# A change to a kernel

A Trainium2 kernel in Tile. Each change is traced through the code before it is run; then its result is given, and at the end why.

## The inputs

From the reference program:

~~~python
D_MODEL = 1024
BATCH = 1
SEQ = 256
DEPTH = 2
N_MIXERS = 2
N_MLSTM = (DEPTH + 1) // 2
N_HGRN = DEPTH // 2
CHUNK = 64
M_HEADS = 8
M_DV = D_MODEL // M_HEADS
M_DQK = M_DV // 2
M_QK = M_HEADS * M_DQK
M_V = M_HEADS * M_DV
M_PROJ = 2 * M_QK + 2 * M_V + 2 * M_HEADS
CONV_K = 4
IGATE_CAP = 15.0
HG_EXPAND = 128
HG_HEADS = D_MODEL // HG_EXPAND
HG_DK = HG_EXPAND
HG_DV = D_MODEL // HG_HEADS
HG_PROJ = 2 * HG_HEADS * HG_DK + 2 * D_MODEL
D_FF = 2816
N_EXPERTS = 8
TOP_K = 2
D_FF_EXPERT = D_FF // 2
EPS = 1e-6
NEG = -1e30
F_FLOOR = 1e-30
DEPTH_2 = 1
MEM_LEN = 256
MOBA_HEADS = 8
MOBA_HEAD_DIM = 64
MOBA_BLOCK = 256
MOBA_TOPK = 3
FOX_HEADS = 8
FOX_HEAD_DIM = 64
MEM_HEADS = 4
MEM_HEAD_DIM = 128
Q_BLOCK = 128
ROPE_THETA = 500000.0
ROPE_FRACTION_DIV = 4
N_BRANCHES = 3
D_FF_2 = ((-((-8 * D_MODEL) // 3)) + 255) // 256 * 256
NORM_EPS = 1e-6
MOBA_WIDTH = MOBA_HEADS * MOBA_HEAD_DIM
FOX_WIDTH = FOX_HEADS * FOX_HEAD_DIM
MEM_WIDTH = MEM_HEADS * MEM_HEAD_DIM
def setup_inputs(seed=0):
    out = dict(first_inputs(seed))
    for name, value in second_inputs(seed + 1).items():
        if name != "x":
            out[name + "_2"] = value
    return out
def setup_inputs(seed=0):
    import zlib
    import numpy as np
    out = dict(_drawn_inputs(seed))
    spreads = {}
    factors = {'norm1_w': 3.685,
     'norm2_w': 2.859,
     'm_i_bias': 8.0,
     'm_conv_b': 8.0,
     'm_norm_w': 6.537,
     'h_norm_w': 4.588,
     'g_q_moba_2': 4.199,
     'g_k_moba_2': 5.651,
     'g_q_fox_2': 4.697,
     'g_k_fox_2': 4.615,
     'g_q_mem_2': 8.0,
     'g_k_mem_2': 8.0,
     'g_mem_2': 5.847,
     'b_forget_2': 32.272}
    for name, (base, spread) in spreads.items():
        noise = np.random.default_rng([zlib.crc32(name.encode()), seed]).standard_normal(out[name].shape)
        drawn = base * np.exp(spread * noise) if base else spread * noise
        out[name] = jnp.asarray(drawn.astype(out[name].dtype))
    for name, factor in factors.items():
        out[name] = (out[name] * factor).astype(out[name].dtype)
    return out
~~~

## The kernel

This version passes the check below. Parts that the changes do not touch are left out, as marked.

~~~python
from collections import deque
from contextlib import ExitStack, contextmanager
import numpy as np
import concourse.bacc as bacc
import concourse.bass as bass
import concourse.tile as tile
from concourse import mybir
from concourse.bass_utils import run_bass_kernel_spmd
F32 = mybir.dt.float32
F32R = mybir.dt.float32r
BF16 = mybir.dt.bfloat16
I32 = mybir.dt.int32
U32 = mybir.dt.uint32
AF = mybir.ActivationFunctionType
ALU = mybir.AluOpType
AX = mybir.AxisListType
P = 128
S = 256
D = 1024
DC = D // P
EPS = 1e-6
WHOLE = {0, 1, 2, 12}
FF = 2816
NE = 8
FFE = 1408
BIG = 1e30
TINY = 2.0 ** -60
def _cols(v):
    v = np.asarray(v).reshape(-1, P)
    return np.ascontiguousarray(v.T)
def _padcol(v):
    out = np.zeros((P, 1), np.float32)
    out[: v.shape[0], 0] = v
    return out
def _constants():
# ... lines 36 to 51 left out
    for n in range(7):
        L = 1 << n
# ... lines 54 to 75 left out
_CST, _CSTOFF = _constants()
def _vectors(i):
    parts = {
# ... lines 79 to 93 left out
        "gq_fox": _cols(np.tile(i["g_q_fox_2"][0], 2)),
        "gk_fox": _cols(np.tile(i["g_k_fox_2"][0], 2)),
# ... lines 96 to 105 left out
    return np.ascontiguousarray(np.concatenate(list(parts.values()), axis=1)), off
def _by_chunk(w):
    return np.ascontiguousarray(np.asarray(w).reshape(DC, P, -1).transpose(1, 0, 2).reshape(P, -1))
def _gate_weights(w):
    out = np.zeros((D, 40), np.float32)
    out[:, 0:8] = w[:, 3072:3080]
    out[:, 32:40] = w[:, 3080:3088]
    return _by_chunk(out)
def _transposed(x):
    return np.ascontiguousarray(np.asarray(x).reshape(S, DC, P).transpose(2, 1, 0).reshape(P, DC * S))
class Kernel:
    def __init__(self, ctx, tc, a, voff, out, tap=None):
# ... lines 118 to 120 left out
        pool = lambda name, **k: ctx.enter_context(tc.tile_pool(name=name, bufs=1, **k))
        self.cp = pool("const")
# ... lines 123 to 128 left out
        self.tiles, self.wide = 0, False
# ... lines 130 to 132 left out
    def t(self, pool, shape, tag, bufs=1, dt=F32):
        self.uid += 1
        return pool.tile(shape, dt, tag=tag, name=f"{tag}_{self.uid}", bufs=bufs)
    def bank(self, tag="ps"):
        return self.t(self.pp, [P, 512], tag, 4)
    def mm(self, out, l, r, start):
        self.nc.tensor.matmul(out, l, r, start=start, stop=True, skip_group_check=True)
    def mm3(self, out, l, r, start):
        self.mm(out, l[0], r[0], start)
        if len(l) == 1:
            return
        self.mm(out, l[0], r[1], False)
        self.mm(out, l[1], r[0], False)
    def act(self, out, in_, f, **k):
        return self.nc.scalar.activation(out, in_, f, **k)
    def stt(self, out, in0, scalar, in1, op0, op1):
        return self.nc.vector.scalar_tensor_tensor(out, in0=in0, scalar=scalar, in1=in1, op0=op0, op1=op1)
    def tt(self, out, a, b, op):
        return self.nc.vector.tensor_tensor(out, a, b, op=op)
    def ts(self, out, a, s1, op0, s2=None, op1=None):
        if op1 is None:
            self.nc.vector.tensor_scalar(out, a, s1, None, op0=op0)
        else:
            self.nc.vector.tensor_scalar(out, a, s1, s2, op0=op0, op1=op1)
    def split(self, hi, lo, src):
        return self.act(hi, src, AF.Copy), self.tt(lo, src, hi.bitcast(F32), ALU.subtract)
    def raw(self, src, tag="raw"):
        t = self.t(self.wp, list(src.shape), tag, self.raws[tag])
        self.nc.sync.dma_start(t, src)
        return t
    def tiles_t(self, w, c0, n=512, nk=DC):
        wv = w.rearrange("(k p) n -> p k n", p=P)
        return [wv[:, k0 : k0 + 4, c0 : c0 + n] for k0 in range(0, nk, 4)]
# ... lines 166 to 168 left out
        def ffn(wg, wu, wd, n):
            late = []
            for c0 in range(0, n, 512):
                m = min(512, n - c0)
                yield from t(wg, c0, m) + t(wu, c0, m) + late
                wv = wd.rearrange("(f p) n -> p f n", p=P)
                late = [wv[:, f : min(f + 2, (c0 + m) // P), :] for f in range(c0 // P, (c0 + m) // P, 2)]
            yield from late
        def columns(name, *starts):
            for c0 in starts:
                yield from t(a[name], c0)
# ... lines 180 to 194 left out
    def load(self):
        src = next(self.plan, None)
        if src is not None:
            self.tiles += 1
            self.loaded.append(self.raw(src, "raw2" if self.wide and self.tiles % 3 == 0 else "raw"))
        return src is not None
    def prepare(self, n):
        while len(self.ready) < n and (self.loaded or self.load()):
            self.ready.append(self.parts(self.loaded.popleft()))
    def weights(self, ahead=True):
        self.prepare(1)
        hl = self.ready.popleft()
        if ahead:
            self.prepare(self.depth)
        return hl
    @contextmanager
    def behind(self, *instructions):
        with ExitStack() as es:
            for ins in instructions:
                es.enter_context(self.tc.issue_after(ins))
            yield
    def held(self):
        return self.behind(*(self.hold.pop() if self.hold else ()))
    def parts(self, raw):
        self.taken += 1
        if self.taken - 1 in WHOLE:
            return (raw,)
        with self.held():
            return self.parts_of(raw)
    def parts_of(self, raw):
        shape = list(raw.shape)
        hi = self.t(self.wp, shape, "whi", 3, F32R)
        lo = self.t(self.wp, shape, "wlo", 3, F32R)
        n = shape[1]
        step = max(1, n // 2)
        for k in range(0, n, step):
            self.split(hi[:, k : k + step, :], lo[:, k : k + step, :], raw[:, k : k + step, :])
        return hi, lo
    def cst(self, name):
        g, o, n = _CSTOFF[name]
        return self.csts[g][:, o : o + n]
    def load_cst(self, pool, g):
        src = self.a[f"cst_{g}"]
        self.csts[g] = self.t(pool, list(src.shape), f"cst_{g}")
        self.nc.scalar.dma_start(self.csts[g], src)
    def vec(self, name, lo=0, n=None):
        o, w = self.voff[name]
        return self.vect[:, o + lo : o + lo + (n or w - lo)]
# ... lines 243 to 257 left out
    def like(self, hl, act, k):
        return [x[:, k, :] for x in act] if len(hl) == 2 else (self.full[:, k, :],)
# ... lines 260 to 265 left out
            def product(k, cb):
                return (
                    banks[cb // 2][:, cb % 2, :],
                    [x[:, k, cb * P : (cb + 1) * P] for x in hl],
                    self.like(hl, act, k0 + k),
                    k0 + k == 0 and cb % 2 == 0,
                )
# ... lines 273 to 312 left out
    def mean_rsqrt(self, pool, sums, n, tag):
        v = self.t(pool, list(sums.shape), tag + "v", 2)
        self.ts(v, sums, 1.0 / n, ALU.mult, EPS, ALU.add)
        return self.rsqrt(pool, v, tag)
    def spread(self, out, col, start):
        self.mm(out, col.to_broadcast([P, P]), self.cst("ident"), start)
    def token_sums(self, out, sq, start, by=None):
        by = self.cst("ones")[:, 0:1] if by is None else by
        for tt in range(2):
            self.mm(out[:, tt, :], sq[:, tt * P : (tt + 1) * P], by, start and tt == 0)
    def stat_begin(self, tag="ps", second=None, together=6):
        self.second, self.together = second, together
        self.st = self.bank(tag)[:, 0 : 2 if second is None else 4].rearrange("p (a b) -> p a b", a=2)
        self.stn = 0
    def stat_add(self, chunk, c=0):
        self.square(chunk, c)()
    def square(self, chunk, c=0):
        n, self.stn = self.stn, self.stn + 1
        together, by = (self.together, None) if self.second is None else (1, self.second[:, c, :])
        sq = self.t(self.tp, [P, S], "sq", 4)
        self.act(sq, chunk, AF.Square)
        if n < together:
            if n > 0:
                self.last_add = self.nc.gpsimd.tensor_tensor(sq, self.squares, sq, op=ALU.add).ins
            self.squares = sq
            if n < together - 1:
                return lambda: None
        return lambda: self.token_sums(self.st, sq, n == together - 1, by)
    def stat_end(self):
        return self.stat_spread(self.stat_tokens())
    def stat_tokens(self):
        n = 1 if self.second is None else 2
        v = self.t(self.tp, [P, 2, n], f"st{n}v", 2)
        self.ts(v[:, :, 0], self.st[:, :, 0], 1.0 / D, ALU.mult, EPS, ALU.add)
        if n == 2:
            self.ts(v[:, :, 1], v[:, :, 0], EPS, ALU.mult)
            self.stt(v[:, :, 1], self.st[:, :, 1], 1.0 / D, v[:, :, 1], ALU.mult, ALU.add)
        return self.rsqrt(self.tp, v, f"st{n}")
    def stat_spread(self, r):
        n = r.shape[2]
        ps = self.bank()[:, : n * S].rearrange("p (a s) -> p a s", a=n)
        for i in reversed(range(n)):
            for tt in range(2):
                self.spread(ps[:, i, tt * P : (tt + 1) * P], r[:, tt, i : i + 1], i == n - 1 and tt == 0)
        return ps[:, 0, :] if n == 1 else ps
    def act_tiles(self):
        return [self.t(self.cp, [P, DC, S], "act_hi", 1, F32R), self.t(self.cp, [P, DC, S], "act_lo", 1, F32R)]
# ... lines 360 to 375 left out
    def scaled(self, x, g, tiles=None):
        hi, lo = tiles or self.act_tiles()
        for c in range(DC):
            self.act(hi[:, c, :], x[:, c, :], AF.Copy, scale=g[:, c : c + 1])
            last = self.stt(lo[:, c, :], x[:, c, :], g[:, c : c + 1], hi[:, c, :].bitcast(F32), ALU.mult, ALU.subtract)
        self.last_normed = [last.ins]
        self.hold = [] if tiles else [[last.ins]] * 3
        return hi, lo
    def held_factor(self, ps):
        r = self.t(self.rest, [P, S], "factor")
        self.act(r, ps, AF.Copy)
        return r
    def ada_tile(self, layer, j, tag="raw2"):
        w = self.t(self.wp, [P, 2, D], tag, self.raws[tag])
        self.nc.sync.dma_start(w, self.a["ada_w"][layer, 2 * j : 2 * j + 2].rearrange("c p k -> p c k"))
        o = layer * 48 + 2 * j
        with self.held():
            for i in range(2):
                last = self.nc.vector.scalar_tensor_tensor(
                    w[:, i, :], in0=w[:, i, :], scalar=1.0, in1=self.cond, op0=ALU.mult, op1=ALU.mult,
                    accum_out=self.mod[:, o + i : o + i + 1],
                )
            self.tt(self.mod[:, o : o + 2], self.mod[:, o : o + 2], self.vec("ada_b", o, 2), ALU.add)
        return last.ins
    def ada_until(self, n):
        while self.ada_now < n:
            self.ada_tile(self.ada_now // 24, self.ada_now % 24)
            self.ada_now += 1
    def ada_step(self, amount):
        self.ada_owed += amount
        while self.ada_owed >= 1:
            self.ada_owed -= 1
            self.ada_until(min(self.ada_now + 1, 48))
# ... lines 409 to 413 left out
        def normed(chunks):
            for c in chunks:
                t = self.t(self.tp, [P, S], "sq", 4)
                self.stt(t, x[:, c, :], g[:, c : c + 1], r, ALU.mult, ALU.mult)
                self.act(self.full[:, c, :], t, AF.Identity, bias=shift[:, c : c + 1])
# ... lines 419 to 437 left out
    def mod_part(self, layer, i):
        o = layer * 48 + i * 8
        return self.mod[:, o : o + 8]
    def gain(self, layer, i, w):
        g = self.t(self.cp, [P, 8], f"gain{layer}{i}", 1)
        self.stt(g, self.mod_part(layer, i), 1.0, w, ALU.add, ALU.mult)
        return g
    def resid(self, ps, c, gate):
        chunk = self.x[:, c, :]
        if gate is None:
            resid = self.tt(chunk, ps, chunk, ALU.add)
        else:
            resid = self.stt(chunk, ps, gate[:, c : c + 1], chunk, ALU.mult, ALU.add)
        self.last_resid = resid.ins
        return self.square(chunk)
    def out_proj(self, act, gate, between=None):
        self.stat_begin()
        self.depth = 2
        for g in range(2):
            self.proj_t(act, between=between, ends=lambda banks, cb: self.resid(banks[cb // 2][:, cb % 2, :], 4 * g + cb, gate))
    def ffn(self, act, gate=None, between=None, factor=None):
        groups = [(c, min(512, FF - c)) for c in range(0, FF, 512)]
        down = [None]
        def do_down(hs, c0, first):
            if down[0] is None:
                down[0] = [self.bank("ps").rearrange("p (a s) -> p a s", a=2) for _ in range(4)]
            for i in range(0, len(hs), 2):
                f = c0 // P + i
                hl = self.weights(f + 2 < FF // P or gate is None)
                def product(j, cb):
                    return (
                        down[0][cb // 2][:, cb % 2, :],
                        [x[:, j, cb * P : (cb + 1) * P] for x in hl],
                        hs[i + j],
                        first and i + j == 0 and cb % 2 == 0,
                    )
# ... lines 474 to 481 left out
                if f + 2 == FF // P:
                    order.sort(key=lambda x: x[1])
                for n, x in enumerate(order):
                    self.mm3(*product(*x))
                    if between and n % 4 == 3:
                        between(0.25)
        with self.tc.tile_pool(name="ffn", bufs=1) as pool:
            pend = None
            for gi, (c0, n) in enumerate(groups):
                bg = self.proj_t(act, n, between=between)
                if factor and gi == 0:
# ... lines 493 to 495 left out
                for b in range(n // 256):
# ... lines 497 to 502 left out
                    else:
                        both = r.unsqueeze(1).to_broadcast([P, 2, S])
                        sv = sg.rearrange("p (a s) -> p a s", a=2)
                        self.tt(sv, bg[b], both, ALU.mult)
                        self.act(sg, sg, AF.Silu)
                        self.tt(sv, sv, both, ALU.mult)
                    self.tt(h, sg, bu[b].rearrange("p a s -> p (a s)"), ALU.mult)
                    self.split(hh.rearrange("p a s -> p (a s)"), hl.rearrange("p a s -> p (a s)"), h)
                    hs += [(hh[:, i, :], hl[:, i, :]) for i in range(2)]
                if pend is not None:
                    do_down(*pend)
                pend = (hs, c0, gi == 0)
            do_down(*pend)
        return down[0]
    def setup(self):
        nc, a = self.nc, self.a
        self.vect = self.t(self.cp, list(a["vecs"].shape), "vecs")
        nc.sync.dma_start(self.vect, a["vecs"])
        self.csts = {}
        self.load_cst(self.cp, "base")
        self.eps = self.t(self.cp, [P, 1], "eps")
        nc.gpsimd.memset(self.eps, EPS)
        self.one = self.t(self.cp, [P, S], "one")
        nc.gpsimd.memset(self.one, 1.0)
        self.identr = self.t(self.cp, [P, P], "identr", 1, F32R)
        nc.vector.tensor_copy(self.identr, self.cst("ident"))
        self.mod = self.t(self.cp, [P, 96], "mod")
    def conditions(self, pool):
        self.cond = self.t(pool, [P, D], "cond")
        for half in range(2):
            ps = self.bank()
            for i in range(4):
                self.spread(ps[:, i * P : (i + 1) * P], self.vec("c", half * 4 + i, 1), i == 0)
            self.act(self.cond[:, half * 512 : (half + 1) * 512], ps, AF.Silu)
    def load_small(self, pool, name, plain=False):
        src = self.a[name]
        n = src.shape[1] // DC
        w = self.t(pool, [P, DC * n], name)
        self.nc.scalar.dma_start(w, src)
        if plain:
            return (w.rearrange("p (k n) -> p k n", k=DC),)
        hl = [self.t(pool, [P, DC, n], name + x, 1, F32R) for x in "hl"]
        with self.behind(*self.last_normed):
            self.split(*[x.rearrange("p k n -> p (k n)") for x in hl], w)
        return hl
    def small(self, out, hl, act):
        for k in range(DC):
            self.mm3(out, [x[:, k, :] for x in hl], self.like(hl, act, k), k == 0)
    def head_norm(self, pool, banks, heads, dst, scale, gain=None, by=None):
        nc = self.nc
        hd = 512 // heads
        ss = self.t(pool, [P, 2, heads], f"ss{heads}", 2)
        for tt in range(2):
            sq = self.t(self.tp, [P, 512], "sg", 2)
            self.act(sq, banks[tt], AF.Square, scale=1.0 if by is None else by[:, tt, :])
            nc.vector.tensor_reduce(ss[:, tt, :], sq.rearrange("p (h d) -> p h d", h=heads), axis=AX.X, op=ALU.add)
        r = self.mean_rsqrt(pool, ss, hd, f"r{heads}")
        if by is not None:
            self.tt(r, r, by.to_broadcast([P, 2, heads]), ALU.mult)
        for tt in range(2):
            y = self.t(self.tp, [P, 512], "h", 2)
            yv = y.rearrange("p (h d) -> p h d", h=heads)
            self.tt(yv, banks[tt].rearrange("p (h d) -> p h d", h=heads), r[:, tt, :].unsqueeze(2).to_broadcast([P, heads, hd]), ALU.mult)
            if gain is not None:
                self.tt(yv, yv, gain.unsqueeze(1).to_broadcast([P, heads, hd]), ALU.mult)
                tab = lambda n: self.cst(n)[:, tt * 8 : tt * 8 + 8].unsqueeze(1).to_broadcast([P, heads, 8])
                a, b, c, d = (self.t(pool, [P, heads, 8], n) for n in ("ra", "rb", "rc", "rd"))
                x1, x2 = yv[:, :, 0:8], yv[:, :, 8:16]
                self.tt(a, x1, tab("cos"), ALU.mult)
                self.tt(b, x2, tab("sin"), ALU.mult)
                self.tt(c, x2, tab("cos"), ALU.mult)
                self.tt(d, x1, tab("sin"), ALU.mult)
                self.tt(x1, a, b, ALU.subtract)
                self.tt(x2, c, d, ALU.add)
            ps = self.bank()
            for c in range(4):
                nc.tensor.transpose(ps[:, c * P : (c + 1) * P], y[:, c * P : (c + 1) * P], self.cst("ident"))
            self.act(dst[:, :, tt * P : (tt + 1) * P], ps.rearrange("p (c t) -> p c t", c=4), AF.Copy, scale=scale)
    def run(self):
# ... lines 582 to 585 left out
        with tc.tile_pool(name="cond", bufs=1) as pool:
# ... lines 587 to 591 left out
            with tc.tile_pool(name="mlstm", bufs=1) as mlstm:
# ... lines 593 to 609 left out
            with tc.tile_pool(name="hgrn", bufs=1) as hgrn:
                act = self.normed(x, self.stat_end(), self.gain(1, 1, self.vec("n1", 8, 8)), self.mod_part(1, 0))
                act = self.hgrn(hgrn, act)
            self.ada_until(48)
        self.wide = False
        with tc.tile_pool(name="moe", bufs=1) as pool:
            kv = self.ctx.enter_context(tc.tile_pool(name="memkv", bufs=1, side="right"))
# ... lines 617 to 622 left out
            self.moe(pool, act, mem)
        self.wide = False
        self.tap("x4", x)
        self.rest = self.ctx.enter_context(tc.tile_pool(name="rest", bufs=1, side="right"))
# ... lines 627 to 641 left out
    def memory_norm(self, pool):
        m = self.raw(self.a["memT"].rearrange("p (c s) -> p c s", c=DC))
        self.stat_begin()
        for c in range(DC):
            self.stat_add(m[:, c, :])
        tiles = [self.t(pool, [P, DC, S], n, 1, F32R) for n in ("yeh", "yel")]
        return self.scaled(m, self.vec("g_mem"), tiles), self.stat_tokens()
    def memory(self, pool, act, by):
        self.head_norm(pool, self.proj_tok(act), 4, self.mk, self.vec("gk_mem"), by=by)
        for tt, bank in enumerate(self.proj_tok(act)):
            self.act(self.mv[:, tt, :], bank, AF.Copy, scale=by[:, tt, :])
    def log_sigmoid(self, pool, f, tag):
        e = self.t(pool, [8, S], tag + "e")
        out = self.t(pool, [8, S], tag + "o")
        self.stt(e, f, -1.0, f, ALU.mult, ALU.max)
        self.act(e, e, AF.Exp, scale=-1.0)
        self.act(e, e, AF.Ln, bias=self.one[:8, 0:1])
        self.stt(out, f, 0.0, e, ALU.min, ALU.subtract)
        return out
    def running_sum(self, out, in_):
        n = in_.shape[0]
        self.nc.vector.tensor_tensor_scan(out, self.one[:n, :], in_, 0.0, op0=ALU.mult, op1=ALU.add)
    def mlstm(self, pool, act):
        nc, a = self.nc, self.a
        self.load_cst(pool, "mlstm")
        gate_w = self.load_small(pool, "gate_w", True)
        q = self.t(pool, [P, 4, S], "q")
        k = self.t(pool, [P, 4, S], "k")
        v = self.t(pool, [P, 2, D], "v")
        so = self.t(pool, [P, DC, S], "so")
        num = self.t(pool, [P, DC, S], "num")
        step = lambda f: self.ada_step(f * 1)
        def convolved(g, dst):
            for b, bank in enumerate(self.proj_t(act, between=step if g else None)):
                for j in range(2):
                    cb = g * 4 + b * 2 + j
                    y = self.t(pool, [P, S], "conv", 2)
                    src = bank[:, j, :]
                    tap = lambda n: self.vec("conv_w", n * 8 + cb, 1)
                    self.act(y, src, AF.Identity, scale=tap(3), bias=self.vec("conv_b", cb, 1))
                    for n in range(3):
                        d = 3 - n
                        self.stt(y[:, d:], src[:, : S - d], tap(n), y[:, d:], ALU.mult, ALU.add)
                    self.act(dst[:, b * 2 + j, :], y, AF.Silu)
        convolved(0, q)
        gp = self.bank()
        self.small(gp[:40, :S], gate_w, act)
        row = lambda tag: self.t(pool, [8, S], tag)
        li, fp, bsum, u, mrun, floor = (row(n) for n in ("li", "fp", "bsum", "u", "mrun", "floor"))
        self.ts(li, gp[0:8, :S], self.vec("i_bias")[:8, :], ALU.add)
        nc.vector.tensor_copy(fp, gp[32:40, :S])
        self.ts(fp, fp, self.vec("f_bias")[:8, :], ALU.add)
        self.act(li, li, AF.Tanh, scale=1.0 / 15.0)
        lf = self.log_sigmoid(pool, fp, "lf")
        self.running_sum(bsum, lf)
        self.stt(u, li, 15.0, bsum, ALU.mult, ALU.subtract)
        nc.vector.tensor_tensor_scan(mrun, u, u, 0.0, op0=ALU.max, op1=ALU.max)
        self.tt(floor, bsum, mrun, ALU.add)
        self.act(floor, floor, AF.Exp, scale=-1.0)
        cols = self.t(pool, [P, 2, 2, 8], "cols")
        cps = self.bank()
        for n, src in enumerate((u, floor)):
            for sc in range(2):
                o = n * 16 + sc * 8
                nc.tensor.transpose(cps[:, o : o + 8], src[:, sc * P : (sc + 1) * P], self.cst("ident")[:8, :8])
        nc.vector.tensor_copy(cols.rearrange("p a b c -> p (a b c)"), cps[:, :32])
        low = self.cst("low")
        decay = []
        for h in range(8):
            pm = self.bank()
            self.mm(pm[:, :S], self.cst("ident")[:8, h : h + 1].to_broadcast([8, P]), mrun, True)
            e = self.t(pool, [P, 384], "e", 8)
            self.stt(e[:, 0:S], pm[:, :S], cols[:, 0, 0, h : h + 1], low, ALU.subtract, ALU.max)
            self.stt(e[:, S:384], pm[:, P:S], cols[:, 0, 1, h : h + 1], low[:, :P], ALU.subtract, ALU.max)
            self.act(e, e, AF.Exp, scale=-1.0)
            decay.append(e)
        convolved(1, k)
        for g in range(2):
            for tt, bank in enumerate(self.proj_tok(act, between=step)):
                self.act(v[:, tt, g * 512 : (g + 1) * 512], bank, AF.Copy)
        sums = self.bank()[:, :32].rearrange("p (n a h) -> p n a h", n=2, a=2)
        for h in range(8):
            c, o = h // 2, (h % 2) * 64
            qh, kh = q[o : o + 64, c, :], k[o : o + 64, c, :]
            ps = self.bank()
            self.mm(ps[:, 0:S], kh[:, 0:P], qh, True)
            self.mm(ps[:, S : S + P], kh[:, P:S], qh[:, P:S], False)
            p = self.t(pool, [P, 384], "p", 2)
            self.stt(p, ps[:, :384], 0.125, decay[h], ALU.mult, ALU.mult)
            pn = self.bank()
            vh = v[:, :, h * P : (h + 1) * P]
            self.mm(pn[:, :S], vh[:, 0, :], p[:, :S], True)
            self.mm(pn[:, P:S], vh[:, 1, :], p[:, S:384], False)
            self.token_sums(sums[:, 0, :, h : h + 1], p[:, :S], h == 0)
            self.mm(sums[:, 0, 1, h : h + 1], p[:, S:384], self.cst("ones")[:, 0:1], False)
            sq = self.t(self.tp, [P, S], "sq", 4)
            self.act(sq, pn[:, :S], AF.Square)
            self.token_sums(sums[:, 1, :, h : h + 1], sq, False)
            last = self.act(num[:, h, :], pn[:, :S], AF.Copy, scale=self.vec("m_norm", h, 1))
        def gates(g):
            banks = self.proj_t(act, between=step)
            with self.tc.issue_after(last.ins):
                for b, bank in enumerate(banks):
                    self.act(so[:, g * 4 + b * 2 : g * 4 + b * 2 + 2, :], bank, AF.Sigmoid)
        gates(0)
        den, ms, den2 = (self.t(pool, [P, 2, 8], n) for n in ("den", "ms", "den2"))
        self.tt(den2, sums[:, 0], cols[:, 1], ALU.max)
        self.stt(den, sums[:, 0], -1.0, den2, ALU.mult, ALU.max)
        self.stt(den2, den, EPS, den, ALU.mult, ALU.mult)
        self.stt(ms, sums[:, 1], 1.0 / P, den2, ALU.mult, ALU.add)
# ... lines 752 to 760 left out
        for c in range(0, DC, 2):
            sl = slice(c, c + 2)
            self.tt(num[:, sl, :], num[:, sl, :], so[:, sl, :], ALU.mult)
            self.split(hi[:, sl, :], lo[:, sl, :], num[:, sl, :])
        self.full = num
        return hi, lo
    def lower_bounds(self):
        self.lb, gam, inv, self.oml = (self.t(self.cp, [P, 8], n) for n in ("lb", "gam", "inv", "oml"))
        self.tt(gam, self.vec("lb"), self.vec("lb"), ALU.subtract)
        self.act(gam, gam, AF.Exp)
        self.nc.vector.reciprocal(inv, gam)
        self.tt(gam, gam, inv, ALU.mult)
        self.tt(self.lb, gam, gam, ALU.subtract)
        self.ts(self.oml, self.lb, -1.0, ALU.mult, 1.0, ALU.add)
    def hgrn(self, pool, act):
        nc, a = self.nc, self.a
# ... lines 777 to 783 left out
        def forgets(g):
# ... lines 785 to 805 left out
            return k, bc
        def queries(between=None):
            q = self.t(pool, [P, 4, S], "q", 2)
            for b, bank in enumerate(self.proj_t(act, between=between)):
                self.act(q[:, 2 * b : 2 * b + 2, :], bank, AF.Silu)
            return q
        def scores(q, k, bc, at, cr):
# ... lines 813 to 820 left out
            for n in range(8):
                L = 1 << n
# ... lines 823 to 879 left out
        def tiles():
            return self.t(pool, [P, 4, 2, P], "aT", 2), self.t(pool, [P, 4, P], "cross")
# ... lines 882 to 884 left out
        def step(amount):
            self.ada_step(amount)
            owed[0] += 2.25 * amount
            while owed[0] >= 1 and todo:
                owed[0] -= 1
                if next(todo[0], "end") == "end":
                    todo.popleft()
# ... lines 892 to 920 left out
        for tt in range(2):
            nc.tensor.transpose(lgp[:, S + tt * 8 : S + tt * 8 + 8], lgt[:, tt * P : (tt + 1) * P], self.cst("ident")[:8, :8])
        nc.vector.tensor_copy(lg.rearrange("p a b -> p (a b)"), lgp[:, S : S + 16])
        xt = [self.t(pool, [P, 2, D], n, 1, F32R) for n in ("xth", "xtl")]
        for tt in range(2):
# ... lines 926 to 935 left out
        sm = lambda tag, shape=(P, 2, 8): self.t(pool, list(shape), tag)
# ... lines 937 to 940 left out
        def first_max(l, m, oh):
            nc.vector.tensor_reduce(m, l, axis=AX.X, op=ALU.max)
            self.tt(eq, l, bcast(m), ALU.is_ge)
            self.tt(eq, eq, desc, ALU.mult)
            nc.vector.tensor_reduce(mx, eq, axis=AX.X, op=ALU.max)
            self.tt(oh, eq, bcast(mx), ALU.is_equal)
# ... lines 947 to 983 left out
    def experts(self, pool, xt, pos, mask, gate, late):
        nc, a = self.nc, self.a
        g2 = self.mod_part(1, 5)
        def load(src):
            if not late:
                return self.weights()
            w = self.t(pool, [P, 4, 512], "late_w")
            w = w.rearrange("p a b -> p (a b)")[:, : src.shape[1] * src.shape[2]].rearrange("p (a b) -> p a b", a=src.shape[1])
            nc.sync.dma_start(w, src)
            return (w,)
        def product(out, x, w, start):
            if not late:
                self.mm3(out, x, w, start)
            else:
                self.mm(out, x[0].bitcast(F32), w[0], start)
                self.mm(out, x[1].bitcast(F32), w[0], False)
        for pr in range(NE // 2):
# ... lines 1001 to 1024 left out
            for i in range(2):
# ... lines 1026 to 1030 left out
                def turned(h, n):
                    hps = self.bank()
                    for f in range(n // P):
                        nc.tensor.transpose(hps[:, f * P : (f + 1) * P], h[:, f * P : (f + 1) * P], self.cst("ident"))
                    ht = [self.t(pool, [P, 512], m, 2, F32R) for m in ("hth", "htl")]
                    self.split(ht[0][:, :n], ht[1][:, :n], hps[:, :n])
                    return ht
                def down(ht, c0, n):
                    nf = n // P
                    if not yb:
                        yb.extend([self.bank(), self.bank()])
                    for f0 in range(0, nf, 2):
                        m = min(2, nf - f0)
                        fc = c0 // P + f0
                        hl = load(wd[:, fc : fc + m, :])
                        for f in range(m):
                            sl = slice((f0 + f) * P, (f0 + f + 1) * P)
                            for half in range(2):
                                product(yb[half], [x[:, sl] for x in ht], [x[:, f, half * 512 : half * 512 + 512] for x in hl], fc + f == 0)
                pend = None
                for c0 in range(0, FFE, 512):
                    n = min(512, FFE - c0)
                    bk = []
                    for wv in (wg, wu):
                        ps = self.bank("acc")
                        for k0 in (0, 4):
                            hl = load(wv[:, k0 : k0 + 4, c0 : c0 + n])
                            for k in range(4):
                                product(ps[:, :n], [x[:, k0 + k, i * P : (i + 1) * P] for x in xe], [x[:, k, :] for x in hl], k0 + k == 0)
                        bk.append(ps)
                        if wv is wg and pend is not None:
                            pend = (turned(pend[0], pend[2]),) + pend[1:]
# ... lines 1063 to 1072 left out
                for half in range(2):
                    hs = slice(half * 512, half * 512 + 512)
                    self.act(ye[0][:, i, hs], yb[half], AF.Copy, scale=gslot[:, i : i + 1])
                    self.stt(ye[1][:, i, hs], yb[half], gslot[:, i : i + 1], ye[0][:, i, hs].bitcast(F32), ALU.mult, ALU.subtract)
            last = not late and pr == NE // 2 - 1
            if last:
                second = self.t(self.cp, [P, DC, 2], "second")
                nc.vector.tensor_copy(second[:, :, 0], self.one[:, :DC])
                self.tt(second[:, :, 1], self.vec("final"), self.vec("final"), ALU.mult)
                self.stat_begin("acc", second)
            for c2 in range(4):
                ps = self.bank()
                for j in range(2):
                    c = 2 * c2 + j
                    for i in range(2):
                        for n in range(2):
                            self.mm(ps[:, j * S : (j + 1) * S], ye[n][:, i, c * P : (c + 1) * P], back[:, i, :], i + n + j == 0)
                    self.stt(self.x[:, c, :], ps[:, j * S : (j + 1) * S], g2[:, c : c + 1], self.x[:, c, :], ALU.mult, ALU.add)
                    if last:
                        self.stat_add(self.x[:, c, :], c)
    def causal_heads(self, pool, q, k, v, y, bias):
        nc = self.nc
        for h in range(8):
            c, o = h // 2, (h % 2) * 64
            qh, kh = q[o : o + 64, c, :], k[o : o + 64, c, :]
            ps = self.bank()
            self.mm(ps[:, 0:P], qh[:, 0:P], kh[:, 0:P], True)
            self.mm(ps[:, P:384], qh[:, P:S], kh, False)
            if bias is not None:
                sel = self.cst("ident")[:8, h : h + 1].to_broadcast([8, P])
                self.mm(ps[:, 0:P], sel, bias[:, 0:P], False)
                self.mm(ps[:, P:384], sel, bias, False)
            self.mm(ps[:, 0:P], self.identb, self.upb, False)
            self.mm(ps[:, S:384], self.identb, self.upb, False)
            nm, sm = (self.t(pool, [P, 2], n, 2) for n in ("nm", "sm"))
            e = self.t(pool, [P, 384], "e", 2)
            for j, sl in enumerate((slice(0, P), slice(P, 384))):
                nc.vector.tensor_reduce(nm[:, j : j + 1], ps[:, sl], axis=AX.X, op=ALU.max, negate=True)
                last = self.act(e[:, sl], ps[:, sl], AF.Exp, bias=nm[:, j : j + 1], accum_out=sm[:, j : j + 1])
            nc.vector.reciprocal(sm, sm)
            for j, sl in enumerate((slice(0, P), slice(P, 384))):
                self.ts(e[:, sl], e[:, sl], sm[:, j : j + 1], ALU.mult)
            pt = self.bank()
            for j in range(3):
                nc.tensor.transpose(pt[:, j * P : (j + 1) * P], e[:, j * P : (j + 1) * P], self.cst("ident"))
            p = self.t(pool, [P, 384], "p", 2)
            nc.vector.tensor_copy(p, pt[:, :384])
            if h % 2 == 0:
                po = self.bank()
            vh = v[:, :, h * 64 : (h + 1) * 64]
            self.mm(po[o : o + 64, :S], vh[:, 0, :], p[:, :S], True)
            self.mm(po[o : o + 64, P:S], vh[:, 1, :], p[:, S:384], False)
            if h % 2:
                self.split(y[0][:, c, :], y[1][:, c, :], po[:, :S])
        return last
    def attention(self, act, both):
        nc, a = self.nc, self.a
        with ExitStack() as es:
            pool = es.enter_context(self.tc.tile_pool(name="attn", bufs=1))
            self.load_cst(pool, "attn")
            self.identb = self.t(pool, [P, P], "identb", 1, BF16)
            nc.vector.tensor_copy(self.identb, self.cst("ident"))
            self.upb = self.t(pool, [P, P], "upb", 1, BF16)
            nc.vector.tensor_copy(self.upb, self.cst("up"))
            merged = self.t(pool, [P, DC, S], "merged")
            flat = lambda x: x.rearrange("p a s -> p (a s)")
            by = both[:, :, 1:2]
            def qk(heads, tag, scale, gain=None, banks=None):
                out = self.t(pool, [P, 4, S], tag, 2)
                self.head_norm(pool, banks or self.proj_tok(act), heads, out, scale, gain, by)
                return out
            def scaled(gain, scale):
                g = self.t(pool, [P, 1], "scaled" + gain)
                self.ts(g, self.vec(gain), scale, ALU.mult)
                return g
            def values():
                v = self.t(self.wp, [P, 2, 512], "raw2", self.raws["raw2"])
                for tt, bank in enumerate(self.proj_tok(act)):
                    self.act(v[:, tt, :], bank, AF.Copy, scale=by[:, tt, :])
                return v
            def gates(last):
                sa = self.t(pool, [P, DC, S], "sa")
                for g in range(2):
                    for b, bank in enumerate(self.proj_t(act)):
                        c = g * 4 + 2 * b
                        self.tt(sa[:, c : c + 2, :], bank, r.unsqueeze(1).to_broadcast([P, 2, S]), ALU.mult)
                with self.tc.issue_after(last.ins):
                    for c in range(0, DC, 2):
                        self.act(sa[:, c : c + 2, :], sa[:, c : c + 2, :], AF.Sigmoid)
                return sa
            def branch(n, y, sa):
                tiles = self.act_tiles() if n == 2 else None
                for g in range(2):
                    for b, bank in enumerate(self.proj_t(y, nk=4)):
                        c = g * 4 + 2 * b
                        sl = slice(c, c + 2)
                        if n == 0:
                            self.tt(merged[:, sl, :], bank, sa[:, sl, :], ALU.mult)
# ... lines 1171 to 1173 left out
                        if n == 2:
                            self.split(*[x[:, sl, :] for x in tiles], merged[:, sl, :])
                return tiles
            def outputs():
                return [self.t(pool, [P, 4, S], n, 1, F32R) for n in ("yh", "yl")]
            banks = self.proj_tok(act)
            factors = self.stat_spread(both)
            r = self.held_factor(factors[:, 1, :])
            q = qk(8, "q", 0.125, self.vec("gq_moba"), banks)
            k = qk(8, "k", 1.0, self.vec("gk_moba"))
            v = values()
            y = outputs()
            for c in range(DC):
                self.stt(self.x[:, c, :], self.x[:, c, :], self.vec("final", c, 1), factors[:, 0, :], ALU.mult, ALU.mult)
            fp = self.bank()
            self.small(fp[:8, :S], self.load_small(pool, "forget_w"), act)
            fl = self.t(pool, [8, S], "fl")
            self.tt(fl, fp[:8, :S], r[:8, :], ALU.mult)
            self.ts(fl, fl, self.vec("b_forget")[:8, :], ALU.add)
            lf = self.log_sigmoid(pool, fl, "lf")
            cum = self.t(pool, [8, S], "cum")
            self.running_sum(cum, lf)
            self.ts(cum, cum, -1.0, ALU.mult)
            sa = gates(self.causal_heads(pool, q, k, v, y, None))
            q = qk(8, "q", scaled("gq_fox", 0.125))
            k = qk(8, "k", self.vec("gk_fox"))
            v = values()
            branch(0, y, sa)
            y = outputs()
            sa = gates(self.causal_heads(pool, q, k, v, y, cum))
            q = qk(4, "q", scaled("gq_mem", 128**-0.5))
            branch(1, y, sa)
            y = outputs()
            for h in range(4):
                ps = self.bank()
                for tt in range(2):
                    self.mm(ps[:, tt * S : (tt + 1) * S], q[:, h, tt * P : (tt + 1) * P], self.mk[:, h, :], tt == 0)
                nm, sm = (self.t(pool, [P, 2], n, 2) for n in ("nm", "sm"))
                nc.vector.tensor_reduce(nm, ps.rearrange("p (a s) -> p a s", a=2), axis=AX.X, op=ALU.max, negate=True)
                e = self.t(pool, [P, 512], "e", 2)
                for j in range(2):
                    sl = slice(j * S, (j + 1) * S)
                    last = self.act(e[:, sl], ps[:, sl], AF.Exp, bias=nm[:, j : j + 1], accum_out=sm[:, j : j + 1])
                nc.vector.reciprocal(sm, sm)
                for j in range(2):
                    sl = slice(j * S, (j + 1) * S)
                    self.ts(e[:, sl], e[:, sl], sm[:, j : j + 1], ALU.mult)
                pt = self.bank()
                for mc in range(2):
                    for tt in range(2):
                        nc.tensor.transpose(pt[:, mc * S + tt * P : mc * S + (tt + 1) * P], e[:, tt * S + mc * P : tt * S + (mc + 1) * P], self.cst("ident"))
                p = self.t(pool, [P, 512], "p", 2)
                nc.vector.tensor_copy(p, pt)
                po = self.bank()
                for mc in range(2):
                    self.mm(po[:, :S], self.mv[:, mc, h * P : (h + 1) * P], p[:, mc * S : (mc + 1) * S], mc == 0)
                self.split(y[0][:, h, :], y[1][:, h, :], po[:, :S])
            tiles = branch(2, y, gates(last))
        self.out_proj(tiles, None)
_WEIGHTS = (
# ... lines 1234 to 1237 left out
def arrays_of(inputs):
    i = {k: np.asarray(v) for k, v in inputs.items()}
    vecs, voff = _vectors(i)
    arrays = {"vecs": vecs, "xT": _transposed(i["x"][0]), "memT": _transposed(i["mem_2"][0])}
    arrays["gate_w"] = _gate_weights(i["m_w_in"][0])
    arrays["router_w"] = _by_chunk(i["moe_router"][0])
    arrays["forget_w"] = _by_chunk(i["w_in_2"][0][:, 3072:3080])
    arrays.update(_CST)
    arrays["ada_w"] = np.ascontiguousarray(i["ada_w"].transpose(0, 2, 1).reshape(2, 6 * DC, P, D))
    for n in _WEIGHTS:
        arrays[n] = np.ascontiguousarray(i[n][0])
    return arrays, voff
def kernel(**inputs):
    arrays, voff = arrays_of(inputs)
    nc = bacc.Bacc("TRN2", target_bir_lowering=False, num_devices=1)
    aps = {}
    for n, v in arrays.items():
        aps[n] = nc.dram_tensor(f"in_{n}_dram", v.shape, mybir.dt.from_np(v.dtype), kind="ExternalInput").ap()
    out = nc.dram_tensor("out_0_dram", (P, DC * S), F32, kind="ExternalOutput").ap()
    with tile.TileContext(nc) as tc, ExitStack() as ctx:
        Kernel(ctx, tc, aps, voff, out).run()
    r = run_bass_kernel_spmd(nc, [{f"in_{n}_dram": v for n, v in arrays.items()}], core_ids=[0])
    o = np.asarray(r.results[0]["out_0_dram"]).reshape(P, DC, S)
    return np.ascontiguousarray(o.transpose(2, 1, 0).reshape(1, S, D))
~~~

## The check

Each version is built for the chip and then run in the instruction-level simulator with its race detector on. The run must end, and the outputs must be finite and agree with the reference within bounds. A version can fail by a data race, a semaphore race, a deadlock, NaN or inf, wrong values, a read of memory that it has not written, or a refusal by the build. The simulator fills memory that was never written with NaN and refuses most reads of bytes that still belong to an earlier tile. Tile gives a tile its slot at its first write; tiles of one tag take their slots in the order in which the code first writes them, while other ready work may be reordered; a deadlock over slots is found when the kernel is built.

## Change 1, to the kernel above

~~~diff
--- before.py
+++ after.py
@@ -527,6 +527,8 @@
         self.identr = self.t(self.cp, [P, P], "identr", 1, F32R)
         nc.vector.tensor_copy(self.identr, self.cst("ident"))
         self.mod = self.t(self.cp, [P, 96], "mod")
+        self.pick = self.t(self.cp, [40, 8], "pick", 1, F32R)
+        nc.vector.tensor_tensor(self.pick, self.cst("ident")[:40, 0:8], self.cst("ident")[:40, 32:40], op=ALU.add)
     def conditions(self, pool):
         self.cond = self.t(pool, [P, D], "cond")
         for half in range(2):
@@ -658,6 +660,14 @@
         self.act(e, e, AF.Ln, bias=self.one[:8, 0:1])
         self.stt(out, f, 0.0, e, ALU.min, ALU.subtract)
         return out
+    def two_rows(self, pool, rows, tag):
+        both = self.t(pool, [40, S], tag, 1, F32R)
+        self.nc.gpsimd.memset(both.bitcast(F32), 0.0)
+        self.act(both[0:8, :], rows, AF.Copy)
+        self.tt(both[32:40, :], rows, both[0:8, :].bitcast(F32), ALU.subtract)
+        return both
+    def row(self, out, both, h, start):
+        self.mm(out, self.pick[:, h : h + 1].to_broadcast([40, P]), both, start)
     def running_sum(self, out, in_):
         n = in_.shape[0]
         self.nc.vector.tensor_tensor_scan(out, self.one[:n, :], in_, 0.0, op0=ALU.mult, op1=ALU.add)
@@ -707,9 +717,10 @@
         nc.vector.tensor_copy(cols.rearrange("p a b c -> p (a b c)"), cps[:, :32])
         low = self.cst("low")
         decay = []
+        mrows = self.two_rows(pool, mrun, "mrows")
         for h in range(8):
             pm = self.bank()
-            self.mm(pm[:, :S], self.cst("ident")[:8, h : h + 1].to_broadcast([8, P]), mrun, True)
+            self.row(pm[:, :S], mrows, h, True)
             e = self.t(pool, [P, 384], "e", 8)
             self.stt(e[:, 0:S], pm[:, :S], cols[:, 0, 0, h : h + 1], low, ALU.subtract, ALU.max)
             self.stt(e[:, S:384], pm[:, P:S], cols[:, 0, 1, h : h + 1], low[:, :P], ALU.subtract, ALU.max)
@@ -721,11 +732,15 @@
                 self.act(v[:, tt, g * 512 : (g + 1) * 512], bank, AF.Copy)
         sums = self.bank()[:, :32].rearrange("p (n a h) -> p n a h", n=2, a=2)
         for h in range(8):
-            c, o = h // 2, (h % 2) * 64
-            qh, kh = q[o : o + 64, c, :], k[o : o + 64, c, :]
-            ps = self.bank()
-            self.mm(ps[:, 0:S], kh[:, 0:P], qh, True)
-            self.mm(ps[:, S : S + P], kh[:, P:S], qh[:, P:S], False)
+            c = h // 2
+            if h % 2 == 0:
+                pair = [self.bank() for _ in range(2)]
+                halves = [(ps, q[o : o + 64, c, :], k[o : o + 64, c, :]) for ps, o in zip(pair, (0, 64))]
+                for ps, qh, kh in halves:
+                    self.mm(ps[:, 0:S], kh[:, 0:P], qh, True)
+                for ps, qh, kh in halves:
+                    self.mm(ps[:, S : S + P], kh[:, P:S], qh[:, P:S], False)
+            ps = pair[h % 2]
             p = self.t(pool, [P, 384], "p", 2)
             self.stt(p, ps[:, :384], 0.125, decay[h], ALU.mult, ALU.mult)
             pn = self.bank()
@@ -1092,38 +1107,43 @@
                         self.stat_add(self.x[:, c, :], c)
     def causal_heads(self, pool, q, k, v, y, bias):
         nc = self.nc
-        for h in range(8):
-            c, o = h // 2, (h % 2) * 64
-            qh, kh = q[o : o + 64, c, :], k[o : o + 64, c, :]
-            ps = self.bank()
-            self.mm(ps[:, 0:P], qh[:, 0:P], kh[:, 0:P], True)
-            self.mm(ps[:, P:384], qh[:, P:S], kh, False)
+        queries = (slice(0, P), slice(P, 384))
+        for c in range(4):
+            pair = [(self.bank(), q[o : o + 64, c, :], k[o : o + 64, c, :]) for o in (0, 64)]
+            for ps, qh, kh in pair:
+                self.mm(ps[:, 0:P], qh[:, 0:P], kh[:, 0:P], True)
+            for ps, qh, kh in pair:
+                self.mm(ps[:, P:384], qh[:, P:S], kh, False)
             if bias is not None:
-                sel = self.cst("ident")[:8, h : h + 1].to_broadcast([8, P])
-                self.mm(ps[:, 0:P], sel, bias[:, 0:P], False)
-                self.mm(ps[:, P:384], sel, bias, False)
-            self.mm(ps[:, 0:P], self.identb, self.upb, False)
-            self.mm(ps[:, S:384], self.identb, self.upb, False)
-            nm, sm = (self.t(pool, [P, 2], n, 2) for n in ("nm", "sm"))
-            e = self.t(pool, [P, 384], "e", 2)
-            for j, sl in enumerate((slice(0, P), slice(P, 384))):
-                nc.vector.tensor_reduce(nm[:, j : j + 1], ps[:, sl], axis=AX.X, op=ALU.max, negate=True)
-                last = self.act(e[:, sl], ps[:, sl], AF.Exp, bias=nm[:, j : j + 1], accum_out=sm[:, j : j + 1])
-            nc.vector.reciprocal(sm, sm)
-            for j, sl in enumerate((slice(0, P), slice(P, 384))):
-                self.ts(e[:, sl], e[:, sl], sm[:, j : j + 1], ALU.mult)
-            pt = self.bank()
-            for j in range(3):
-                nc.tensor.transpose(pt[:, j * P : (j + 1) * P], e[:, j * P : (j + 1) * P], self.cst("ident"))
-            p = self.t(pool, [P, 384], "p", 2)
-            nc.vector.tensor_copy(p, pt[:, :384])
-            if h % 2 == 0:
-                po = self.bank()
-            vh = v[:, :, h * 64 : (h + 1) * 64]
-            self.mm(po[o : o + 64, :S], vh[:, 0, :], p[:, :S], True)
-            self.mm(po[o : o + 64, P:S], vh[:, 1, :], p[:, S:384], False)
-            if h % 2:
-                self.split(y[0][:, c, :], y[1][:, c, :], po[:, :S])
+                for i, (ps, qh, kh) in enumerate(pair):
+                    self.row(ps[:, 0:P], bias[:, 0:P], 2 * c + i, False)
+                    self.row(ps[:, P:384], bias, 2 * c + i, False)
+            for ps, qh, kh in pair:
+                self.mm(ps[:, 0:P], self.identb, self.upb, False)
+                self.mm(ps[:, S:384], self.identb, self.upb, False)
+            probs = []
+            for ps, qh, kh in pair:
+                nm, sm = (self.t(pool, [P, 2], n, 2) for n in ("nm", "sm"))
+                e = self.t(pool, [P, 384], "e", 2)
+                for j, sl in enumerate(queries):
+                    nc.vector.tensor_reduce(nm[:, j : j + 1], ps[:, sl], axis=AX.X, op=ALU.max, negate=True)
+                    last = self.act(e[:, sl], ps[:, sl], AF.Exp, bias=nm[:, j : j + 1], accum_out=sm[:, j : j + 1])
+                nc.vector.reciprocal(sm, sm)
+                for j, sl in enumerate(queries):
+                    self.ts(e[:, sl], e[:, sl], sm[:, j : j + 1], ALU.mult)
+                pt = self.bank()
+                for j in range(3):
+                    nc.tensor.transpose(pt[:, j * P : (j + 1) * P], e[:, j * P : (j + 1) * P], self.cst("ident"))
+                p = self.t(pool, [P, 384], "p", 2)
+                nc.vector.tensor_copy(p, pt[:, :384])
+                probs.append(p)
+            po = self.bank()
+            heads = [(po[i * 64 : i * 64 + 64], v[:, :, (2 * c + i) * 64 : (2 * c + i + 1) * 64], p) for i, p in enumerate(probs)]
+            for out, vh, p in heads:
+                self.mm(out[:, :S], vh[:, 0, :], p[:, :S], True)
+            for out, vh, p in heads:
+                self.mm(out[:, P:S], vh[:, 1, :], p[:, S:384], False)
+            self.split(y[0][:, c, :], y[1][:, c, :], po[:, :S])
         return last
     def attention(self, act, both):
         nc, a = self.nc, self.a
@@ -1194,6 +1214,7 @@
             cum = self.t(pool, [8, S], "cum")
             self.running_sum(cum, lf)
             self.ts(cum, cum, -1.0, ALU.mult)
+            cum = self.two_rows(pool, cum, "cumrows")
             sa = gates(self.causal_heads(pool, q, k, v, y, None))
             q = qk(8, "q", scaled("gq_fox", 0.125))
             k = qk(8, "k", self.vec("gk_fox"))
~~~

### Trace

1. The hunks in order.
- `setup`: new `pick` [40, 8] F32R in `self.cp`, written by a VectorE add of two slices of `ident`.
- New `two_rows`: tile [40, S] F32R, with a GpSimd memset through `both.bitcast(F32)`, a ScalarE copy into rows 0:8 and a VectorE subtract into rows 32:40. New `row`: a matmul of `pick[:, h]` broadcast to [40, P] against `both`.
- `mlstm` decay loop: tag "mrows"; `pm` is now written by `row`.
- `mlstm` head loop: two "ps" banks are taken at even h, and both score products are issued first.
- `causal_heads`: the loop runs over pairs c; tags "ps" (4 slots), "nm", "sm", "e", "p" (2 slots each).
- `attention`: `cum` becomes the "cumrows" tile.

2. Values of `pick`. Column h is ident[:40, h] + ident[:40, 32+h], so it holds ones at rows h and 32+h. Both inputs start at partition 0 and are [40, 8]. `row` then gives both[h] + both[32+h], which is hi + lo of row h. `load_cst(self.cp, "base")` precedes it, and the line just above already reads `ident`, so the source is written.

3. Coverage of `both`. The memset writes all 40 × 256 elements, rows 0:8 and 32:40 are overwritten, and rows 8:32 stay 0.0. The matmul contracts over 40 partitions, and 0 × 0 adds nothing there. All three writes are accesses to one pool tile, ordered by Tile as write-after-write and read-after-write.

4. Partitions of the subtract. `self.tt(both[32:40, :], rows, both[0:8, :].bitcast(F32), ALU.subtract)` has two SBUF inputs, both starting at partition 0. The Trainium skill, "VectorE: DVE Perf Modes", says the back end refuses a `tensor_tensor` whose SBUF inputs start at different partitions; these agree. The output starts at 32, a quadrant start, and that page treats a changed output quadrant as a held instruction. Its hang condition needs inputs in different quadrants, which is absent here.

5. Is the memset a legal producer for an F32R matmul operand? `row` reads `both` as F32R against an F32R `pick`. Every printed F32R tile of the passing code is written under its F32R name: `split` writes `hi` and `lo` directly, `identr` comes from `tensor_copy`, and `.bitcast(F32)` appears only on reads. Here `memset(both.bitcast(F32), 0.0)` writes through the F32 view, and rows 8:32 reach the matmul with that as their only writer. The value 0.0 is exact, so the numbers are unaffected. Whether the build demands an F32R-typed writer, the Trainium skill does not say. This stays open as a risk of refusal and is not shown by a printed line.

6. Decay loop. `pm[:, :S]` is [128, 256], started with True, with K = 40, M = 128. hi + lo recovers `mrun` to the precision of the split. `mrun` is a running maximum of the finite `u`, so lo is finite.

7. Slots of "ps" in the `mlstm` head loop. `sums = self.bank()` is a "ps" tile, read after h = 7, so it holds one slot from its first write. The order of first writes:
- h=0: A0, B0 (2 live); `p` reads A0, which frees it; pn0 is written next, then `sums` by `token_sums(..., h == 0)`. If A0 is still unreleased, A0, B0, pn0 and sums make 4, which fits.
- h=1: pn1 needs a slot. A0's only reader is the `stt` of h=0, and B0's is the `stt` of h=1; both precede it. Free.
- h=2: A1 and B1 need two of the three remaining slots. B0, pn0 and pn1 have all their readers earlier in program order. pn2 then takes the third: sums, A1, B1, pn2 = 4.
- h=3: pn3 waits for A1, released by the `stt` of h=2, which depends on nothing later.
- h=6, 7 repeat this; afterwards only `sums` is live for `gates(0)`, as before the change.
No wait points at a later instruction, provided no other "ps" tile is live on entry. `proj_tok` and `proj_t` are left out, but the last `v` banks are drained by the copies just before the loop.

8. Accumulation bits there. A: `ps[:, 0:S]` with start True clears the bank's bits on four quadrants; `ps[:, S:S+P]` with False overwrites clear columns. B's start touches only its own bank. The `sums` chain is unchanged.

9. Row tiles. The pair uses partitions 0:64 and 64:128, two row tiles that may run together. The Trainium skill, "PSUM — Partial Sum Buffer", says different row tiles must not write one bank at once. A and B are separate live tiles, hence separate banks, so the paired issue is safe.

10. Neighbours within one bank in `causal_heads`. The queue for c=0 is A(rows 0:64), B(64:128), A, B, then with bias `row` A, A, B, B (rows 0:40), then four full-array mask products.
- Bank A: rows 0:64, then rows 0:40, which share array rows.
- Bank B: `mm(ps[:, P:384], qh[:, P:S], kh)` on rows 64:128, later `row` on rows 0:40 into the same bank. These are disjoint rows. Between them stand the two `row` products into A, of 128 and 256 columns. The first follows an A product on rows 0:64 but can overlap the B product. The second uses the same rows as the first, and B's `row` follows both on those same rows.
Matmuls start and end in program order. B's `row` thus starts two products later on occupied rows, about 384 columns against the 256 of the B product. That gap is timing, not a semaphore, so a conflict report is possible; the old order placed the rows 0:8 product directly after the rows 64:128 product in one bank, which was closer still.

11. Slots in `causal_heads`. c=0: A, B, ptA (3), ptB (4), then po needs one. A was released by its Exp, long before. c=1: A', B' take slots whose readers are earlier in order. With `bias` None, the `factors` banks are read before the call. "p" has 2 slots and both are live until the `po` products; the next pair's copies wait on those earlier products. c=3 ends the same way.

12. `po`. `po[0:64]` and `po[64:128]` each start with True on [:, :S]; the second clears only quadrants 2 and 3, so head 2c's bits survive for its `[:, P:S]` accumulation. Both use K = 128 and differ by column tile. Heads 2c+i match the columns of `v` and the index of `row`.

13. Space. Growth is 1 KiB per partition in each of two pools plus 32 bytes; no total can be formed from the printed lines.

14. Weighing. No fault is certain from the printed lines. The riskiest new access is the F32R read of rows 8:32 of `both`, closed for values and coverage by the memset line, though its F32 view could draw a refusal at build. Second is the bank B row-tile order, third the space. A pass is forecast, with refusal the likeliest alternative.

Verdict before the run: it passes the check (chance of passing: 62 in 100).

### Result

The version failed with a data race.

~~~text
PsumBankConflict: PSUM bank conflict (core 0): PE WRITE(ps_2081_12973) and the earlier PE WRITE(ps_2081_12973) both use PSUM bank 1, partitions 0-31, and nothing orders them: the earlier instruction is PE instruction #6309 and engine PE is only synchronized with PE instructions through #6209. PSUM collision: two Tensor Engine matmuls from different row tiles (stationary operands at SBUF partitions 64 and 0, tiling mode 64x128) write the same PSUM bank quadrant (partitions 0-127 and 0-127) without ordering. The PE array runs different row tiles of one tiling mode concurrently; on trn2 this is NRT error 1004 (PSUM_COLLISION) at 4 or more fp32 columns per matmul and silently wrong sums at 1-2 columns.
Prior Instruction I-12977 :  PE Matmult out=[dt.float32@ps_2081_12973_set+128:[[512, 128], [1, 256]]] in=[dt.float32@k_2039_12676_set+65536:[[1024, 64], [1, 256]], dt.float32@q_2019_12571_set+65664:[[1024, 64], [1, 128]]] start_tensor_calc=False stop_tensor_calc=True tile_size=(64, 128) tile_position=(64, 0) 
Current Instruction I-12980 :  PE Matmult out=[dt.float32@ps_2081_12973_set:[[512, 128], [1, 128]]] in=[dt.float32r@cumrows_1948_12132_set:[[256, 40], [1, 128]], dt.float32r@pick_7_78_set+1:[[8, 40], [0, 128]]] start_tensor_calc=False stop_tensor_calc=True tile_size=(64, 128) tile_position=(0, 0) 
~~~

## Trying a fix

Step 10 found it: I-12977 is bank B's second score product (row tile 64), I-12980 its first `row` product (row tile 0). The 40 rows of `pick` and `cumrows` round to 64, matching the scores' tiling mode. Full height, like the masks, removes the separate row tile.

~~~diff
--- before.py
+++ after.py
@@ -528,6 +528,6 @@
         nc.vector.tensor_copy(self.identr, self.cst("ident"))
         self.mod = self.t(self.cp, [P, 96], "mod")
-        self.pick = self.t(self.cp, [40, 8], "pick", 1, F32R)
-        nc.vector.tensor_tensor(self.pick, self.cst("ident")[:40, 0:8], self.cst("ident")[:40, 32:40], op=ALU.add)
+        self.pick = self.t(self.cp, [P, 8], "pick", 1, F32R)
+        nc.vector.tensor_tensor(self.pick, self.cst("ident")[:, 0:8], self.cst("ident")[:, 32:40], op=ALU.add)
     def conditions(self, pool):
         self.cond = self.t(pool, [P, D], "cond")
@@ -662,5 +662,5 @@
         return out
     def two_rows(self, pool, rows, tag):
-        both = self.t(pool, [40, S], tag, 1, F32R)
+        both = self.t(pool, [P, S], tag, 1, F32R)
         self.nc.gpsimd.memset(both.bitcast(F32), 0.0)
         self.act(both[0:8, :], rows, AF.Copy)
@@ -668,5 +668,5 @@
         return both
     def row(self, out, both, h, start):
-        self.mm(out, self.pick[:, h : h + 1].to_broadcast([40, P]), both, start)
+        self.mm(out, self.pick[:, h : h + 1].to_broadcast([P, P]), both, start)
     def running_sum(self, out, in_):
         n = in_.shape[0]
~~~

With 128 contracted rows, `row` spans the whole array, as the mask products into the same banks already do after the 64-row scores. The memset and the identity slices write all 128 rows, and rows 40:128 contribute zeros. Each tile keeps its bytes per partition, so space is unchanged. The remaining risk is a later fault in the paired loop that the first report hid; the banks, column tiles and slots counted there give no sign of one. Chance of passing: 90 in 100.

The patched version passed the check.

The run confirms that the patched version builds and passes the whole check; it was not run on a chip. The patch cures the fault: a 128-row product has no separate 64-row tile. It gives up any overlap of a `row` product with the scores of row tile 64 in `causal_heads`. The taller operand also serves `mlstm`, where `row` has its bank to itself and comes before `k` is written, so it meets no scores there. The paired scores stay, and the check reports no other fault.

## Why change 1 failed

The Trainium skill, "PSUM — Partial Sum Buffer", gives the rule: two TensorE writes from different row tiles of one tiling mode must not hit one bank quadrant unordered, and it names error 1004. Before the change a 64-row score product and the bias product followed each other directly in one bank, but the 8-row `sel` likely fell into a smaller tiling mode. Whether the two writes of the failing version overlap on a chip, with two products between them, was not tried.

The trace in hindsight. Step 10 found the pair and wrote "a conflict report is possible", then discounted it with "the old order placed the rows 0:8 product directly after the rows 64:128 product in one bank, which was closer still". That assumed that an 8-row and a 40-row product are tiled alike. The skill's rule carries the words "of one tiling mode", which step 9 dropped. The printed `to_broadcast([40, P])` exceeds one 32-row strip, which points to a 64-row tile, the mode of `q[o : o + 64, c, :]`.

Step 10's count of 384 against 256 columns is right but is timing; the detector asks for an ordering, and none is printed. Step 14 therefore ranked this pair too low, in second place, and its forecast of a pass was false. It ranked step 5's refusal first, yet the failing version and the patched version both built with that memset.

To carry over. When a change alters the contraction size, the start partition or the order of a matmul that writes a bank shared with partial-row matmuls, work out the tile size and row tile it falls into. Check whether it and another writer of the same bank and quadrant are different row tiles of one tiling mode with nothing that orders them. The two products issued in between here were no ordering for the checker.
